# A change to a kernel

A Trainium2 kernel in Tile. Each change is traced through the code before it is run; then its result is given, and at the end why.

## The inputs

From the reference program:

~~~python
D_MODEL = 1024
BATCH = 1
SEQ = 1024
DEPTH = 1
DEC_BATCH = 8
DEC_SEQ = 1
PAST_LEN = 8192
PAGE_SIZE = 128
D_A = D_MODEL
CHUNK = 128
N_GROUPS_A = D_A // CHUNK
GD_A = D_A // N_GROUPS_A
D_B = D_MODEL
POOL_WINDOWS = (2, 4, 8, 16)
N_GROUPS_B = len(POOL_WINDOWS)
GD_B = D_B // N_GROUPS_B
POOL_BUF = max(POOL_WINDOWS) - 1
PLE_DIM = 256
EPS = 1e-6
SPLITS = (D_A, 2 * D_A, 3 * D_A, 3 * D_A + D_B, 3 * D_A + 2 * D_B, 3 * D_A + 2 * D_B + D_MODEL)
D_IN = 3 * D_A + 2 * D_B + 2 * D_MODEL
kernel_name = "gated_chunk_gmlp_pool_hybrid_step"
_drawn_inputs = setup_inputs
def setup_inputs(seed: int = 0) -> dict:
    key = jax.random.key(seed)
    ks = jax.random.split(key, 32)
    f32 = jnp.float32
    nrm = lambda k, shape, s: jax.random.normal(k, shape, f32) * s
    return {
        "x_prompt": nrm(ks[0], (BATCH, SEQ, D_MODEL), 1.0),
        "x_sample": nrm(ks[1], (DEC_BATCH, DEC_SEQ, D_MODEL), 1.0),
        "state_pool": nrm(ks[2], (DEPTH, DEC_BATCH, POOL_BUF, D_B), 1.0),
        "p_prompt": nrm(ks[3], (DEPTH, BATCH, SEQ, PLE_DIM), 1.0),
        "p_sample": nrm(ks[4], (DEPTH, DEC_BATCH, DEC_SEQ, PLE_DIM), 1.0),
        "pre_g": 1.0 + nrm(ks[5], (DEPTH, D_MODEL), 0.02),
        "w_in": nrm(ks[6], (DEPTH, D_MODEL, D_IN), D_MODEL ** -0.5),
        "ln_g": 1.0 + nrm(ks[7], (DEPTH, D_A), 0.02),
        "ln_b": nrm(ks[8], (DEPTH, D_A), 0.02),
        "w_s": nrm(ks[9], (DEPTH, N_GROUPS_A, CHUNK, CHUNK), CHUNK ** -0.5),
        "b_s": 1.0 + nrm(ks[10], (DEPTH, N_GROUPS_A, CHUNK), 0.02),
        "w_pool": nrm(ks[11], (DEPTH, N_GROUPS_B, GD_B, GD_B), GD_B ** -0.5),
        "pool_scale": 1.0 + nrm(ks[12], (DEPTH, D_B), 0.02),
        "w_pa": nrm(ks[13], (DEPTH, D_A, D_MODEL), D_A ** -0.5),
        "w_pb": nrm(ks[14], (DEPTH, D_B, D_MODEL), D_B ** -0.5),
        "w_out": nrm(ks[15], (DEPTH, D_MODEL, D_MODEL), D_MODEL ** -0.5),
        "post_g": 1.0 + nrm(ks[16], (DEPTH, D_MODEL), 0.02),
        "w_ple": nrm(ks[17], (DEPTH, PLE_DIM, D_MODEL), PLE_DIM ** -0.5),
        "w_pg": nrm(ks[18], (DEPTH, D_MODEL, D_MODEL), D_MODEL ** -0.5),
        "ple_in_g": 1.0 + nrm(ks[19], (DEPTH, D_MODEL), 0.02),
        "ple_out_g": 1.0 + nrm(ks[20], (DEPTH, D_MODEL), 0.02),
    }
def setup_inputs(seed=0):
    import zlib
    import numpy as np
    out = dict(_drawn_inputs(seed))
    spreads = {}
    factors = {'ln_g': 8.01,
     'ln_b': 8.462,
     'b_s': 33.898,
     'pool_scale': 23.579,
     'post_g': 13.128,
     'ple_in_g': 29.597,
     'ple_out_g': 19.795}
    for name, (base, spread) in spreads.items():
        noise = np.random.default_rng([zlib.crc32(name.encode()), seed]).standard_normal(out[name].shape)
        drawn = base * np.exp(spread * noise) if base else spread * noise
        out[name] = __import__('jax').numpy.asarray(drawn.astype(out[name].dtype))
    for name, factor in factors.items():
        out[name] = (out[name] * factor).astype(out[name].dtype)
    return out
~~~

## The kernel

This version passes the check below. Lines that stand in the diff are not repeated here, as marked.

~~~python
from contextlib import ExitStack
import concourse.bass as bass
import concourse.tile as tile
from concourse import mybir
from concourse._compat import with_exitstack
from concourse.masks import make_identity
F32 = mybir.dt.float32
F32R = mybir.dt.float32r
BF16 = mybir.dt.bfloat16
AF = mybir.ActivationFunctionType
ALU = mybir.AluOpType
P = 128
D = 1024
NB = D // P
SEQ = 1024
NS = 8
T = SEQ + NS
NJ = 3
JW = T // NJ
HALF = 512
EPS = 1e-6
POOL_BUF = 15
WINDOWS = (2, 4, 8, 16)
PLE = 256
SLOTS = 52
U0, V0, ZA0, XB0, ZB0, GA0, GB0 = (i * D for i in range(7))
@with_exitstack
def tile_hybrid_step(
    ctx: ExitStack,
    tc: tile.TileContext,
    x_prompt, x_sample, state_pool, p_prompt, p_sample, pre_g, w_in, ln_g, ln_b,
    w_s, b_s, w_pool, pool_scale, w_pa, w_pb, w_out, post_g, w_ple, w_pg,
    ple_in_g, ple_out_g,
    y_prompt, y_sample, o_chunk_v, o_pool, o_schunk_v, o_spool,
):
    nc = tc.nc
    cpool = ctx.enter_context(tc.tile_pool(name="consts", bufs=1))
    spool = ctx.enter_context(tc.tile_pool(name="slots", bufs=SLOTS))
    small = ctx.enter_context(tc.tile_pool(name="small", bufs=48))
    psum = ctx.enter_context(tc.tile_pool(name="psum", bufs=8, space=bass.MemoryType.PSUM))
    x_prompt, p_prompt, y_prompt = x_prompt[0], p_prompt[0, 0], y_prompt[0]
    x_sample, p_sample, y_sample = x_sample[:, 0], p_sample[0, :, 0], y_sample[:, 0]
    w_in, w_pa, w_pb, w_out, w_ple, w_pg = w_in[0], w_pa[0], w_pb[0], w_out[0], w_ple[0], w_pg[0]
    w_s, b_s, w_pool, state = w_s[0], b_s[0], w_pool[0], state_pool[0]
    n_name = [0]
    def slot(name, shape=(P, T), dt=F32):
        n_name[0] += 1
        return spool.tile(list(shape), dt, tag="slot", name=f"{name}_{n_name[0]}", bufs=SLOTS,
                          padded_shape=None)
    def sm(name):
        n_name[0] += 1
        return small.tile([P, 1], F32, tag="sm", name=f"{name}_{n_name[0]}")
    def bank(name):
        n_name[0] += 1
        return psum.tile([P, 512], F32, tag="bank", name=f"{name}_{n_name[0]}")
    f32 = lambda ap: ap.bitcast(F32)
    def split(src, hi, lo):
        nc.scalar.activation(out=hi, in_=src, func=AF.Copy)
        nc.vector.tensor_tensor(out=lo, in0=src, in1=f32(hi), op=ALU.subtract)
    def dma(out, in_):
        nc.sync.dma_start(out=out, in_=in_)
    ident = cpool.tile([P, P], F32, tag="ident", name="ident")
    make_identity(nc, ident)
    mhalf = cpool.tile([P, 1], F32, tag="mhalf", name="mhalf")
    nc.gpsimd.memset(mhalf, -0.5)
    rc = cpool.tile([P, POOL_BUF], F32, tag="rc", name="rc")
    for j in range(POOL_BUF):
        nc.gpsimd.memset(rc[:, j : j + 1], 1.0 / (j + 1))
    junk = cpool.tile([P, D], BF16, tag="junk", name="junk")
    def rstd(parts, n=P):
        t = sm("ms")
        if len(parts) == 2:
            s = sm("ss")
            nc.gpsimd.tensor_tensor(out=s[:n], in0=parts[0][:n], in1=parts[1][:n], op=ALU.add)
        else:
            s = parts[0]
        nc.gpsimd.tensor_scalar(out=t[:n], in0=s[:n], scalar1=1.0 / D, scalar2=EPS,
                                op0=ALU.mult, op1=ALU.add)
        r = sm("rstd")
        nc.gpsimd.tensor_tensor(out=r[:n], in0=t[:n], in1=mhalf[:n], op=ALU.pow)
        return r
    def square_sum(src, n=P):
        s = sm("ssq")
        nc.scalar.activation(out=junk[:n, : src.shape[1]], in_=src, func=AF.Square, accum_out=s[:n])
        return s
    class Moving:
# ... lines 87 to 101 stand in the diff
        for k in range(w.nk):
            wh, wl = w.at(n, k)
            nc.tensor.matmul(ps, hi(k), wh, start=k == 0, stop=False)
            nc.tensor.matmul(ps, hi(k), wl, start=False, stop=False)
            nc.tensor.matmul(ps, lo(k), wh, start=False, stop=k == w.nk - 1)
    def sample_matmul(st, w, n):
        ps = bank("sps")
        for k in range(w.nk):
            wh, wl = w.at(n, k)
            nc.tensor.matmul(ps, st[:, k, :], wh, start=k == 0, stop=False)
            nc.tensor.matmul(ps, st[:, k, :], wl, start=False, stop=k == w.nk - 1)
        low = slot("slow", (P, HALF))
        nc.scalar.activation(out=low[:NS, :], in_=ps[32 : 32 + NS, :], func=AF.Copy)
        full = slot("sfull", (P, HALF))
        nc.vector.tensor_tensor(out=full[:NS, :], in0=ps[:NS, :], in1=low[:NS, :], op=ALU.add)
        return full
    def transposed_split(ps, gain, hi, lo):
        if gain is None:
            nc.scalar.activation(out=hi, in_=ps, func=AF.Copy)
            nc.vector.tensor_tensor(out=lo, in0=ps, in1=f32(hi), op=ALU.subtract)
        else:
            nc.scalar.activation(out=hi, in_=ps, func=AF.Copy, scale=gain)
            nc.vector.scalar_tensor_tensor(out=lo, in0=ps, scalar=gain, in1=f32(hi),
                                           op0=ALU.mult, op1=ALU.subtract)
    def transpose_pair(srcs, hi, lo, t0, gains, nk):
        n = len(srcs) * P
        for k2 in range(0, nk, 2):
            ps = bank("pst")
            for kk in range(2):
                for i, s in enumerate(srcs):
                    o = kk * n + i * P
                    nc.tensor.transpose(ps[:, o : o + P], s[:, (k2 + kk) * P : (k2 + kk + 1) * P], ident)
            for kk in range(2):
                k = k2 + kk
                transposed_split(ps[:, kk * n : (kk + 1) * n], gains[k],
                                 hi[k][:, t0 : t0 + n], lo[k][:, t0 : t0 + n])
    def sample_stationary(src, gains, nk):
        st = slot("sst", (P, nk, P), F32R)
        nc.gpsimd.memset(f32(st), 0.0)
        for k4 in range(0, nk, 4):
            m = min(4, nk - k4)
            ps = bank("psst")
            for kk in range(m):
                nc.tensor.transpose(ps[:, kk * P : (kk + 1) * P],
                                    src[:, (k4 + kk) * P : (k4 + kk + 1) * P], ident)
            for kk in range(m):
# ... lines 148 to 207 stand in the diff
        nm = sm("nmean")
        nc.gpsimd.tensor_scalar(out=nm[:n], in0=s[:n], scalar1=-1.0 / D, scalar2=None, op0=ALU.mult)
        ssq = sm("vssq")
        nc.scalar.activation(out=junk[:n], in_=v[:n], func=AF.Square, bias=nm[:n], accum_out=ssq[:n])
        r = rstd([ssq], n)
        nc.vector.tensor_scalar(out=v[:n], in0=v[:n], scalar1=nm[:n], scalar2=r[:n],
# ... lines 214 to 260 stand in the diff
                             start=True, stop=True)
# ... lines 262 to 295 stand in the diff
            self.src, self.nk, self.rhs, self.done = src, nk, rhs, done
    def start_load(u):
        u.raw = slot("wraw", (P, u.nk, P))
        dma(u.raw, u.src.rearrange("(k p) m -> p k m", p=P))
    def start_split(u):
        u.hi = slot("whi", (P, u.nk, P), F32R)
        u.lo = slot("wlo", (P, u.nk, P), F32R)
        split(u.raw, u.hi, u.lo)
    def products(u):
        hi, lo = u.rhs()
        ps = [bank("acc") for _ in range(NJ)]
        for k in range(u.nk):
            for i, (w, x) in enumerate(((u.hi, hi), (u.hi, lo), (u.lo, hi))):
                for j in range(NJ):
                    nc.tensor.matmul(ps[j][:, :JW], w[:, k, :], x[k][:, j * JW : (j + 1) * JW],
                                     start=k == 0 and i == 0, stop=k == u.nk - 1 and i == 2)
        return [p[:, :JW] for p in ps]
    def js(t, j):
        return t[:, j * JW : (j + 1) * JW]
    def activated(ps, func, name):
        t = slot(name)
        for j in range(NJ):
            nc.scalar.activation(out=js(t, j), in_=ps[j], func=func)
        return t
    def mul(out, a, b):
        nc.vector.tensor_tensor(out=out, in0=a, in1=b, op=ALU.mult)
    def split_tile(src, name):
        hi, lo = slot(name + "h", dt=F32R), slot(name + "l", dt=F32R)
        split(src, hi, lo)
        return hi, lo
    x_rhs = lambda: (xh, xl)
    inp = lambda c0, b: w_in[:, c0 + b * P : c0 + (b + 1) * P]
    gates = {}
    ya_h, ya_l = [None] * NB, [None] * NB
    yb_h, yb_l = [None] * NB, [None] * NB
    m1 = [None] * NB
    def do_u(b):
        def done(ps):
            gates["u", b] = activated(ps, AF.Gelu_apprx_tanh, "u")
        return Unit(inp(U0, b), NB, x_rhs, done)
    def do_za(b):
        def done(ps):
            z = activated(ps, AF.Silu, "za")
            g = gates.pop(("u", b))
            mul(g, g, z)
            mul(g, g, smix[b])
            ya_h[b], ya_l[b] = split_tile(g, "ya")
        return Unit(inp(ZA0, b), NB, x_rhs, done)
    def do_gate(c0, b, key):
        def done(ps):
            gates[key, b] = activated(ps, AF.Sigmoid, key)
        return Unit(inp(c0, b), NB, x_rhs, done)
    def do_pa(b):
        def done(ps):
            m1[b] = gates.pop(("ga", b))
            for j in range(NJ):
                mul(js(m1[b], j), ps[j], js(m1[b], j))
# ... lines 353 to 358 stand in the diff
            levels = w.bit_length() - 1
            if b == 0:
                st = slot("state", (P, D))
                dma(st[: NS * POOL_BUF], state.rearrange("b r d -> (b r) d"))
                state_sb["s"] = st
                state_sb["tail"] = slot("tail", (P, D))
            if b % 2 == 0:
                m = small.tile([P, NS], F32, tag="mask", name=f"mask{b}", bufs=2)
                nc.gpsimd.memset(m, 1.0)
                nc.gpsimd.affine_select(out=m, in_=m, pattern=[[-POOL_BUF, NS]], compare_op=ALU.is_ge,
                                        fill=0.0, base=w - 1 - POOL_BUF, channel_multiplier=1)
                nc.gpsimd.affine_select(out=m, in_=m, pattern=[[POOL_BUF, NS]], compare_op=ALU.is_ge,
                                        fill=0.0, base=POOL_BUF - 1, channel_multiplier=-1)
                state_sb["m"] = m
            x = activated(ps, AF.Copy, "xb")
            n = NS * POOL_BUF
# ... lines 375 to 383 stand in the diff
            for lev in range(levels):
                d = 1 << lev
                o = free.pop(0)
                nc.vector.tensor_tensor(out=o[:, d:SEQ], in0=s[:, d:SEQ], in1=s[:, : SEQ - d], op=ALU.add)
                nc.gpsimd.tensor_copy(out=o[:, :d], in_=s[:, :d])
                if s is not x:
                    free.append(s)
                s = o
            nc.vector.tensor_tensor(out=s[:, SEQ:T], in0=sp[:, :NS], in1=x[:, SEQ:T], op=ALU.add)
            fix = small.tile([P, POOL_BUF], F32, tag="fix", name=f"fix{b}", bufs=2)
            nc.vector.tensor_tensor(out=fix[:, : w - 1], in0=s[:, : w - 1], in1=rc[:, : w - 1], op=ALU.mult)
            nc.vector.scalar_tensor_tensor(out=s, in0=s, scalar=1.0 / w, in1=x,
                                           op0=ALU.mult, op1=ALU.subtract)
# ... lines 397 to 406 stand in the diff
            gates["zb", b] = activated(ps, AF.Silu, "zb")
        return Unit(inp(ZB0, b), NB, x_rhs, done)
    def do_mix(b):
        g, half = divmod(b, 2)
# ... lines 411 to 430 stand in the diff
    for b in range(NB):
# ... lines 432 to 568 stand in the diff
_OUTS = [((1, 1024, 1024), 'float32'), ((8, 1, 1024), 'float32'), ((1, 1, 128, 1024), 'float32'),
         ((1, 1, 15, 1024), 'float32'), ((1, 8, 1, 1024), 'float32'), ((1, 8, 15, 1024), 'float32')]
def kernel(**inputs):
    import numpy as _np
    import concourse.bacc as _bacc
    import concourse.tile as _tile
    from concourse import mybir as _mybir
    from concourse.bass_utils import run_bass_kernel_spmd as _run
    nc = _bacc.Bacc("TRN2", target_bir_lowering=False, num_devices=1, dynamic_dma_scratch_size=1024)
    arrays, args = {}, []
    for name in _INS:
        a = _np.ascontiguousarray(inputs[name])
        arrays[f"in_{name}_dram"] = a
        args.append(nc.dram_tensor(f"in_{name}_dram", a.shape, _mybir.dt.from_np(a.dtype), kind="ExternalInput").ap())
    for i, (shape, dtype) in enumerate(_OUTS):
        dt = _mybir.dt.from_np(_np.dtype(dtype))
        args.append(nc.dram_tensor(f"out_{i}_dram", shape, dt, kind="ExternalOutput").ap())
    with _tile.TileContext(nc) as tc:
        tile_hybrid_step(tc, *args)
    r = _run(nc, [arrays], core_ids=[0])
    return tuple(r.results[0][f"out_{i}_dram"] for i in range(len(_OUTS)))
~~~

## The check

Each version is built for the chip and then run in the instruction-level simulator with its race detector on. The run must end, and the outputs must be finite and agree with the reference within bounds. A version can fail by a data race, a semaphore race, a deadlock, NaN or inf, wrong values, a read of memory that it has not written, or a refusal by the build. The simulator fills memory that was never written with NaN and refuses most reads of bytes that still belong to an earlier tile. Tile gives a tile its slot at its first write; tiles of one tag take their slots in the order in which the code first writes them, while other ready work may be reordered; a deadlock over slots is found when the kernel is built. The race detector takes semaphore waits and drains, with what follows from them, as order. Queue order serves between TensorE's matmuls and transposes, except in the row-tile case below; on another engine it does not order a compute instruction's write after an earlier compute instruction's read, whatever the distance. It also counts as data races, when nothing orders them, two engines on one PSUM bank and 32-partition quadrant, reads included; two matmuls from different row tiles of one tiling mode into one bank and quadrant; and two Pool instructions in which different Q7 cores both read or both write the same 16 partitions, the cores being counted from each operand's start partition. A wait on an engine's compute instruction covers its earlier compute instructions. Most reads of SBUF or PSUM bytes last written under another tensor's name are refused, padding included.

## Change 1, to the kernel above

~~~diff
--- before.py
+++ after.py
@@ -87,15 +87,20 @@
         def __init__(self, src, nk, name):
             self.src, self.nk, self.name = src, nk, name
             self.raw, self.hi, self.lo = {}, {}, {}
-        def load(self, n):
+        def fetch(self, n):
             for kk in range(self.nk // 2):
-                r = slot(f"{self.name}raw", (P, 2, HALF))
+                r = self.raw[n, kk] = slot(f"{self.name}raw", (P, 2, HALF))
                 dma(r, self.src[kk * 2 * P : (kk + 1) * 2 * P, n * HALF : (n + 1) * HALF]
                     .rearrange("(k p) m -> p k m", p=P))
+        def cut(self, n):
+            for kk in range(self.nk // 2):
                 hi = slot(f"{self.name}hi", (P, 2, HALF), F32R)
                 lo = slot(f"{self.name}lo", (P, 2, HALF), F32R)
-                split(r, hi, lo)
+                split(self.raw.pop((n, kk)), hi, lo)
                 self.hi[n, kk], self.lo[n, kk] = hi, lo
+        def drop(self, n):
+            for kk in range(self.nk // 2):
+                del self.hi[n, kk], self.lo[n, kk]
         def at(self, n, k):
             return self.hi[n, k // 2][:, k % 2, :], self.lo[n, k // 2][:, k % 2, :]
     def token_matmul(ps, hi, lo, w, n):
@@ -148,60 +153,57 @@
                 transposed_split(ps[:, kk * P : kk * P + NS], gains[k4 + kk],
                                  st[:, k4 + kk, :NS], st[:, k4 + kk, 32 : 32 + NS])
         return st
-    def normed(src_dram, n=P):
+    def loaded(src_dram, n=P):
         xt = slot("x", (P, D))
         if n < P:
             nc.gpsimd.memset(xt, 0.0)
         dma(xt[:n], src_dram)
+        return xt
+    def norm(xt, n=P):
         r = rstd([square_sum(xt[:n], n)], n)
         nc.vector.tensor_scalar_mul(xt[:n], xt[:n], r[:n])
-        return xt
+    def x_pair(pair):
+        return [loaded(x_prompt[t * P : (t + 1) * P, :]) for t in (2 * pair, 2 * pair + 1)]
+    xts = {0: x_pair(0)}
     vecs = cpool.tile([P, P], F32, tag="vecs", name="vecs")
     nc.gpsimd.memset(vecs, 0.0)
-    for i, v in enumerate((pre_g, ple_in_g, pool_scale)):
+    for i, v in enumerate((pre_g, pool_scale)):
         dma(vecs[i * NB : (i + 1) * NB, :], v[0].rearrange("(k p) -> k p", p=P))
-    first = [normed(x_prompt[t * P : (t + 1) * P, :]) for t in range(2)]
     wv = Moving(w_in[:, V0 : V0 + D], NB, "wv")
+    wv.fetch(0)
+    xts[1] = x_pair(1)
+    for xt in xts[0]:
+        norm(xt)
     vps = bank("vecs")
     nc.tensor.transpose(vps[:, :P], vecs, ident)
-    gvec = cpool.tile([P, 3 * NB], F32, tag="gvec", name="gvec")
-    nc.vector.tensor_copy(gvec, vps[:, : 3 * NB])
+    gvec = cpool.tile([P, 2 * NB], F32, tag="gvec", name="gvec")
+    nc.vector.tensor_copy(gvec, vps[:, : 2 * NB])
     col = lambda i, k: gvec[:, i * NB + k : i * NB + k + 1]
     pre_cols = [col(0, k) for k in range(NB)]
-    ple_cols = [col(1, k) for k in range(NB)]
     xh = [slot("xh", dt=F32R) for _ in range(NB)]
     xl = [slot("xl", dt=F32R) for _ in range(NB)]
-    transpose_pair(first, xh, xl, 0, pre_cols, NB)
-    wv.load(0)
-    wv.load(1)
-    def spatial_weights():
-        ws = slot("ws", (P, NB, P))
-        dma(ws, w_s.rearrange("h t s -> t h s"))
-        w00 = cpool.tile([P, NB], F32, tag="w00", name="w00")
-        dma(w00, w_s[:, 0, 0].partition_broadcast(P))
+    def x_transposed(pair):
+        transpose_pair(xts.pop(pair), xh, xl, 2 * pair * P, pre_cols, NB)
+    def row_broadcast(src, name):
+        t = slot(name, (P, D))
+        dma(t, src.partition_broadcast(P))
+        return t
+    def spatial_weights(ws, w00):
         diag = cpool.tile([P, NB, NS], F32, tag="diag", name="diag")
         for h in range(NB):
             nc.gpsimd.tensor_scalar(out=diag[:, h, :], in0=ident[:, :NS], scalar1=w00[:, h : h + 1],
                                     scalar2=None, op0=ALU.mult)
         nc.gpsimd.affine_select(out=ws, in_=ws, pattern=[[0, NB], [-1, P]], compare_op=ALU.is_ge,
                                 fill=0.0, base=0, channel_multiplier=1)
-        wh = slot("wsh", (P, NB, P), F32R)
-        wl = slot("wsl", (P, NB, P), F32R)
+        tiles = []
         for h4 in range(0, NB, 4):
+            w = slot("wst", (P, 4, 2, P), F32R)
             ps = bank("psw")
             for i in range(4):
                 nc.tensor.transpose(ps[:, i * P : (i + 1) * P], ws[:, h4 + i, :], ident)
-            split(ps.rearrange("p (h t) -> p h t", t=P), wh[:, h4 : h4 + 4, :], wl[:, h4 : h4 + 4, :])
-        return wh, wl, diag
-    def row_broadcast(src, name):
-        t = slot(name, (P, D))
-        dma(t, src.partition_broadcast(P))
-        return t
-    lng = row_broadcast(ln_g[0], "lng")
-    lnb = row_broadcast(ln_b[0], "lnb")
-    bsb = row_broadcast(b_s.rearrange("h t -> (h t)"), "bsb")
-    smix = None
-    wsh = wsl = diag = None
+            split(ps.rearrange("p (h t) -> p h t", t=P), w[:, :, 0, :], w[:, :, 1, :])
+            tiles.append(w)
+        return tiles, diag
     def layernorm(v, sums, n=P):
         s = sm("vsum")
         nc.gpsimd.tensor_tensor(out=s[:n], in0=sums[0][:n], in1=sums[1][:n], op=ALU.add)
@@ -214,47 +216,51 @@
                                 op0=ALU.add, op1=ALU.mult)
         nc.vector.tensor_tensor(out=v[:n], in0=v[:n], in1=lng[:n], op=ALU.mult)
         nc.vector.tensor_tensor(out=v[:n], in0=v[:n], in1=lnb[:n], op=ALU.add)
-    def v_half(t, n, v, sums):
+    vt, vsums, vhi, vlo = {}, {}, {}, {}
+    def v_half(t, n):
+        if n == 0:
+            vt[t], vsums[t] = slot("v", (P, D)), []
         ps = bank("v")
         cols = slice(t * P, (t + 1) * P)
         token_matmul(ps, lambda k: xh[k][:, cols], lambda k: xl[k][:, cols], wv, n)
         s = sm("vs")
-        nc.scalar.activation(out=v[:, n * HALF : (n + 1) * HALF], in_=ps, func=AF.Gelu_apprx_tanh,
-                             accum_out=s)
-        sums.append(s)
-    def v_finish(t, v, sums):
-        layernorm(v, sums)
+        nc.scalar.activation(out=vt[t][:, n * HALF : (n + 1) * HALF], in_=ps,
+                             func=AF.Gelu_apprx_tanh, accum_out=s)
+        vsums[t].append(s)
+    def v_finish(t):
+        v = vt[t]
+        layernorm(v, vsums[t])
         if t == NB - 1:
             dma(o_chunk_v[0, 0], v)
-        hi = slot("vh", (P, D), F32R)
-        lo = slot("vl", (P, D), F32R)
-        split(v, hi, lo)
-        return hi, lo
-    def spatial(t, hi, lo):
-        for h4 in range(0, NB, 4):
-            ps = bank("mix")
-            for h in range(h4, h4 + 4):
-                o = ps[:, (h - h4) * P : (h - h4 + 1) * P]
-                c = slice(h * P, (h + 1) * P)
-                nc.tensor.matmul(o, hi[:, c], wsh[:, h, :], start=True, stop=False)
-                nc.tensor.matmul(o, hi[:, c], wsl[:, h, :], start=False, stop=False)
-                nc.tensor.matmul(o, lo[:, c], wsh[:, h, :], start=False, stop=True)
-            for h in range(h4, h4 + 4):
-                nc.vector.tensor_tensor(out=smix[h][:, t * P : (t + 1) * P],
-                                        in0=ps[:, (h - h4) * P : (h - h4 + 1) * P],
-                                        in1=bsb[:, h * P : (h + 1) * P], op=ALU.add)
-    def sample_v(xst):
-        v = slot("sv", (P, D))
-        nc.gpsimd.memset(v, 0.0)
-        sums = []
-        for n in range(2):
-            full = sample_matmul(xst, wv, n)
-            s = sm("svs")
-            nc.scalar.activation(out=v[:NS, n * HALF : (n + 1) * HALF], in_=full[:NS, :],
-                                 func=AF.Gelu_apprx_tanh, accum_out=s[:NS])
-            sums.append(s)
-        layernorm(v, sums, NS)
-        dma(o_schunk_v[0, :, 0], v[:NS])
+        vhi[t], vlo[t] = slot("vh", (P, D), F32R), slot("vl", (P, D), F32R)
+        split(v, vhi[t], vlo[t])
+    def spatial(pair):
+        for h in range(NB):
+            w = wst[h // 4][:, h % 4]
+            ps = bank("mix").rearrange("p (t c s) -> p t c s", t=2, c=2)
+            c = slice(h * P, (h + 1) * P)
+            for i in range(2):
+                t = 2 * pair + i
+                nc.tensor.matmul(ps[:, i], vhi[t][:, c], w, start=True, stop=False)
+                nc.tensor.matmul(ps[:, i, 0], vlo[t][:, c], w[:, 0], start=False, stop=True)
+            o = smix[h][:, 2 * pair * P : (2 * pair + 2) * P].rearrange("p (t s) -> p t s", t=2)
+            nc.vector.tensor_tensor(out=o, in0=ps[:, :, 0], op=ALU.add,
+                                    in1=bsb[:, c].unsqueeze(1).to_broadcast([P, 2, P]))
+            nc.vector.tensor_tensor(out=o, in0=ps[:, :, 1], in1=o, op=ALU.add)
+    sv, sv_sums = [], []
+    def sample_v(n):
+        if n == 0:
+            sv.append(slot("sv", (P, D)))
+            nc.gpsimd.memset(sv[0], 0.0)
+        full = sample_matmul(xst, wv, n)
+        s = sm("svs")
+        nc.scalar.activation(out=sv[0][:NS, n * HALF : (n + 1) * HALF], in_=full[:NS, :],
+                             func=AF.Gelu_apprx_tanh, accum_out=s[:NS])
+        sv_sums.append(s)
+    def sample_finish():
+        layernorm(sv[0], sv_sums, NS)
+        dma(o_schunk_v[0, :, 0], sv[0][:NS])
+    def sample_spatial(v):
         ps = bank("smix")
         for h in range(NB):
             nc.tensor.matmul(ps[:, h * NS : (h + 1) * NS], v[:, h * P : (h + 1) * P], diag[:, h, :],
@@ -262,34 +268,62 @@
         for h in range(NB):
             nc.vector.tensor_scalar(out=smix[h][:, SEQ:T], in0=ps[:, h * NS : (h + 1) * NS],
                                     scalar1=bsb[:, h * P : h * P + 1], scalar2=None, op0=ALU.add)
-    waiting = []
-    sample_x = normed(x_sample, NS)
-    xst = None
-    for pair in range(NB // 2):
-        toks = (2 * pair, 2 * pair + 1)
-        vs = [(slot("v", (P, D)), []) for _ in toks]
-        if pair == 0:
-            nxt = [normed(x_prompt[t * P : (t + 1) * P, :]) for t in (2, 3)]
-        for t, (v, sums) in zip(toks, vs):
-            v_half(t, 0, v, sums)
-        if pair < NB // 2 - 1:
-            transpose_pair(nxt, xh, xl, (2 * pair + 2) * P, pre_cols, NB)
-            if pair < NB // 2 - 2:
-                nxt = [normed(x_prompt[t * P : (t + 1) * P, :]) for t in (2 * pair + 4, 2 * pair + 5)]
-        if pair == 0:
-            wsh, wsl, diag = spatial_weights()
-            smix = [slot("smix") for _ in range(NB)]
-            xst = sample_stationary(sample_x, pre_cols, NB)
-            for k in range(NB):
-                nc.gpsimd.tensor_copy(out=xh[k][:, SEQ:T], in_=f32(xst[:, k, :NS]))
-                nc.gpsimd.tensor_copy(out=xl[k][:, SEQ:T], in_=f32(xst[:, k, 32 : 32 + NS]))
-        for w in waiting:
-            spatial(*w)
-        for t, (v, sums) in zip(toks, vs):
-            v_half(t, 1, v, sums)
-        if pair == 1:
-            sample_v(xst)
-        waiting = [(t, *v_finish(t, v, sums)) for t, (v, sums) in zip(toks, vs)]
+    x_transposed(0)
+    wv.cut(0)
+    wv.fetch(1)
+    for xt in xts[1]:
+        norm(xt)
+    ws = slot("ws", (P, NB, P))
+    dma(ws, w_s.rearrange("h t s -> t h s"))
+    w00 = cpool.tile([P, NB], F32, tag="w00", name="w00")
+    dma(w00, w_s[:, 0, 0].partition_broadcast(P))
+    lng = row_broadcast(ln_g[0], "lng")
+    lnb = row_broadcast(ln_b[0], "lnb")
+    bsb = row_broadcast(b_s.rearrange("h t -> (h t)"), "bsb")
+    xts[2] = x_pair(2)
+    v_half(0, 0)
+    v_half(1, 0)
+    x_transposed(1)
+    wv.cut(1)
+    v_half(2, 0)
+    v_half(3, 0)
+    wst, diag = spatial_weights(ws, w00)
+    v_half(0, 1)
+    v_half(1, 1)
+    for xt in xts[2]:
+        norm(xt)
+    for t in (0, 1):
+        v_finish(t)
+    v_half(2, 1)
+    v_half(3, 1)
+    x_transposed(2)
+    smix = [slot("smix") for _ in range(NB)]
+    spatial(0)
+    for t in (2, 3):
+        v_finish(t)
+    v_half(4, 0)
+    v_half(5, 0)
+    spatial(1)
+    xts[3] = x_pair(3)
+    sample_x = loaded(x_sample, NS)
+    for xt in xts[3]:
+        norm(xt)
+    norm(sample_x, NS)
+    v_half(4, 1)
+    v_half(5, 1)
+    x_transposed(3)
+    xst = sample_stationary(sample_x, pre_cols, NB)
+    for k in range(NB):
+        nc.gpsimd.tensor_copy(out=xh[k][:, SEQ:T], in_=f32(xst[:, k, :NS]))
+        nc.gpsimd.tensor_copy(out=xl[k][:, SEQ:T], in_=f32(xst[:, k, 32 : 32 + NS]))
+    for t in (4, 5):
+        v_finish(t)
+    for t in (6, 7):
+        v_half(t, 0)
+    spatial(2)
+    sample_v(0)
+    for t in (6, 7):
+        v_half(t, 1)
     units = []
     class Unit:
         def __init__(self, src, nk, rhs, done):
@@ -353,6 +387,15 @@
         return Unit(w_pa[:, b * P : (b + 1) * P], NB, lambda: (ya_h, ya_l), done)
     state_sb = {}
     q_h, q_l = {}, {}
+    later = []
+    def tail_of(b, x):
+        tail = state_sb["tail"]
+        ps = bank("tail")
+        nc.tensor.transpose(ps[:, :P], x[:, T - P : T], ident)
+        nc.scalar.activation(out=tail[96:P, b * P : (b + 1) * P], in_=ps[96:P, :P], func=AF.Copy)
+        if b == NB - 1:
+            dma(o_pool[0, 0], tail[P - NS - POOL_BUF : P - NS, :])
+            dma(o_spool[0, :, POOL_BUF - 1, :], tail[P - NS : P, :])
     def do_xb(b):
         def done(ps):
             w = WINDOWS[b // 2]
@@ -375,9 +418,7 @@
             sp = bank("state")
             nc.tensor.matmul(sp[:, :NS], state_sb["s"][:n, b * P : (b + 1) * P], state_sb["m"][:n, :],
                              start=True, stop=True)
-            nc.tensor.transpose(sp[:, P : 2 * P], x[:, T - P : T], ident)
-            nc.scalar.activation(out=state_sb["tail"][96:P, b * P : (b + 1) * P],
-                                 in_=sp[96:P, P : 2 * P], func=AF.Copy)
+            later.append(lambda: tail_of(b, x))
             s, free = x, [slot("win")]
             if levels > 1:
                 free.append(slot("win"))
@@ -397,10 +438,6 @@
             nc.vector.tensor_tensor(out=s[:, : w - 1], in0=fix[:, : w - 1], in1=x[:, : w - 1],
                                     op=ALU.subtract)
             q_h[b], q_l[b] = split_tile(s, "q")
-            if b == NB - 1:
-                tail = state_sb["tail"]
-                dma(o_pool[0, 0], tail[P - NS - POOL_BUF : P - NS, :])
-                dma(o_spool[0, :, POOL_BUF - 1, :], tail[P - NS : P, :])
         return Unit(inp(XB0, b), NB, x_rhs, done)
     def do_zb(b):
         def done(ps):
@@ -411,20 +448,34 @@
         def done(ps):
             z = gates.pop(("zb", b))
             for j in range(NJ):
-                nc.vector.scalar_tensor_tensor(out=js(z, j), in0=ps[j], scalar=col(2, b), in1=js(z, j),
+                nc.vector.scalar_tensor_tensor(out=js(z, j), in0=ps[j], scalar=col(1, b), in1=js(z, j),
                                                op0=ALU.mult, op1=ALU.mult)
             yb_h[b], yb_l[b] = split_tile(z, "yb")
         return Unit(w_pool[g][:, half * P : (half + 1) * P], 2,
                     lambda: ([q_h[2 * g], q_h[2 * g + 1]], [q_l[2 * g], q_l[2 * g + 1]]), done)
-    m_h, m_l = [None] * NB, [None] * NB
+    m_h, m_l = {}, {}
+    mst = {}
+    def m_split(b):
+        c, k = divmod(b, 4)
+        if not mst:
+            mst["t"] = slot("mst", (P, NB, P), F32R)
+            nc.gpsimd.memset(f32(mst["t"]), 0.0)
+        for q in range(4):
+            if k == 0 or (c, q) not in m_h:
+                m_h[c, q] = slot("mh", (P, 4, 2 * P), F32R)
+                m_l[c, q] = slot("ml", (P, 4, 2 * P), F32R)
+            split(m1[b][:, q * 2 * P : (q + 1) * 2 * P], m_h[c, q][:, k, :], m_l[c, q][:, k, :])
+        st = mst["t"]
+        split(m1[b][:, SEQ:T], st[:, b, :NS], st[:, b, 32 : 32 + NS])
+        m1[b] = None
     def do_pb(b):
         def done(ps):
             g = gates.pop(("gb", b))
             for j in range(NJ):
                 mul(js(g, j), ps[j], js(g, j))
             nc.vector.tensor_tensor(out=m1[b], in0=m1[b], in1=g, op=ALU.add)
-            if b == NB - 1:
-                m_h[b], m_l[b] = split_tile(m1[b], "m")
+            if b >= NB - 2:
+                m_split(b)
         return Unit(w_pb[:, b * P : (b + 1) * P], NB, lambda: (yb_h, yb_l), done)
     for q in range(0, NB, 2):
         units += [do_u(q), do_u(q + 1), do_za(q), do_za(q + 1)]
@@ -432,137 +483,209 @@
         units += [do_gate(GA0, b, "ga"), do_pa(b)]
     for g in range(0, NB, 2):
         units += [do_xb(g), do_xb(g + 1), do_zb(g), do_zb(g + 1), do_mix(g), do_mix(g + 1)]
-    for b in range(NB):
+    for b in range(NB - 2):
         units += [do_gate(GB0, b, "gb"), do_pb(b)]
+    for b in (NB - 2, NB - 1):
+        units.append(do_gate(GB0, b, "gb"))
+    for b in (NB - 2, NB - 1):
+        units.append(do_pb(b))
     wo = Moving(w_out, NB, "wo")
     LOAD, SPLIT = 2, 1
     for i in range(LOAD):
         start_load(units[i])
     for i in range(SPLIT):
         start_split(units[i])
+    for t in (6, 7):
+        v_finish(t)
+    sample_v(1)
+    sample_finish()
     for i, u in enumerate(units):
         if i + LOAD < len(units):
             start_load(units[i + LOAD])
         if i + SPLIT < len(units):
             start_split(units[i + SPLIT])
-        if i == 1:
-            for w in waiting:
-                spatial(*w)
+        if i == len(units) - 2:
+            for b in range(NB - 2):
+                m_split(b)
+            wo.fetch(0)
         if i == len(units) - 1:
-            for b in range(NB - 1):
-                m_h[b], m_l[b] = split_tile(m1[b], "m")
-            wo.load(0)
-        u.done(products(u))
+            wo.cut(0)
+        ps = products(u)
+        for f in later:
+            f()
+        later.clear()
+        u.done(ps)
         if i == 0:
             dma(o_spool[0, :, : POOL_BUF - 1, :], state[:, 1:, :])
-    postb = row_broadcast(post_g[0], "postb")
-    wo.load(1)
-    mst = slot("mst", (P, NB, P), F32R)
-    nc.gpsimd.memset(f32(mst), 0.0)
-    for k in range(NB):
-        nc.gpsimd.tensor_copy(out=mst[:, k, :NS], in_=f32(m_h[k][:, SEQ:T]))
-        nc.gpsimd.tensor_copy(out=mst[:, k, 32 : 32 + NS], in_=f32(m_l[k][:, SEQ:T]))
+            later.append(lambda: (spatial(3), sample_spatial(sv[0])))
     S = NB
-    groups = [(0, 1), (2, 3, S), (4, 5), (6, 7)]
     rows = lambda t: NS if t == S else P
     x_of = lambda t: x_sample if t == S else x_prompt[t * P : (t + 1) * P, :]
     y_of = lambda t: y_sample if t == S else y_prompt[t * P : (t + 1) * P, :]
-    h_of = {}
     wg = Moving(w_pg, NB, "wg")
-    for gi, group in enumerate(groups):
-        xs = {}
-        parts = {t: [] for t in group}
-        for t in group:
-            xs[t] = slot("xres", (P, D))
-            dma(xs[t][: rows(t)], x_of(t))
-            h_of[t] = slot("h", (P, D))
-        for n in range(2):
-            cols = slice(n * HALF, (n + 1) * HALF)
-            for t in group:
-                r = rows(t)
-                if t == S:
-                    ps = sample_matmul(mst, wo, n)
-                else:
-                    ps = bank("o")
-                    tok = slice(t * P, (t + 1) * P)
-                    token_matmul(ps, lambda k: m_h[k][:, tok], lambda k: m_l[k][:, tok], wo, n)
-                parts[t].append(square_sum(ps[:r, :HALF], r))
-                mul(h_of[t][:r, cols], ps[:r, :HALF], postb[:r, cols])
-            if gi == len(groups) - 1:
-                wg.load(n)
-        for t in group:
-            r = rows(t)
-            rs = rstd(parts[t], r)
-            nc.vector.scalar_tensor_tensor(out=h_of[t][:r], in0=h_of[t][:r], scalar=rs[:r],
-                                           in1=xs[t][:r], op0=ALU.mult, op1=ALU.add)
-    ph = [slot("ph", dt=F32R) for _ in range(2)]
-    pl = [slot("pl", dt=F32R) for _ in range(2)]
-    none = [None] * NB
-    for pair in range(NB // 2):
-        src = []
-        for t in (2 * pair, 2 * pair + 1):
-            pt = slot("p", (P, PLE))
-            dma(pt, p_prompt[t * P : (t + 1) * P, :])
-            src.append(pt)
-        transpose_pair(src, ph, pl, 2 * pair * P, none, 2)
-    psl = slot("psamp", (P, PLE))
-    nc.gpsimd.memset(psl, 0.0)
-    dma(psl[:NS], p_sample)
-    pst = sample_stationary(psl, none, 2)
     we = Moving(w_ple, 2, "we")
-    we.load(0)
-    we.load(1)
-    outb = row_broadcast(ple_out_g[0], "outb")
-    def gate_input(t):
+    postb = row_broadcast(post_g[0], "postb")
+    wo.fetch(1)
+    h_of, o_parts = {}, {}
+    def out_half(t, n):
+        r = rows(t)
+        cols = slice(n * HALF, (n + 1) * HALF)
+        if n == 0:
+            h_of[t], o_parts[t] = slot("h", (P, D)), []
+        if t == S:
+            ps = sample_matmul(mst["t"], wo, n)
+        else:
+            ps = bank("o")
+            tok = slice(t % 2 * P, (t % 2 + 1) * P)
+            token_matmul(ps, lambda k: m_h[k // 4, t // 2][:, k % 4, tok],
+                         lambda k: m_l[k // 4, t // 2][:, k % 4, tok], wo, n)
+        o_parts[t].append(square_sum(ps[:r, :HALF], r))
+        mul(h_of[t][:r, cols], ps[:r, :HALF], postb[:r, cols])
+    def out_finish(t):
+        r = rows(t)
+        xs = slot("xres", (P, D))
+        dma(xs[:r], x_of(t))
+        rs = rstd(o_parts[t], r)
+        nc.vector.scalar_tensor_tensor(out=h_of[t][:r], in0=h_of[t][:r], scalar=rs[:r], in1=xs[:r],
+                                       op0=ALU.mult, op1=ALU.add)
+    hn_of, ready = {}, {}
+    def gate_norm(t):
         r = rows(t)
         h = h_of[t]
         rs = rstd([square_sum(h[:r], r)], r)
-        hn = slot("hn", (P, D))
+        hn = hn_of[t] = slot("hn", (P, D))
         if t == S:
             nc.gpsimd.memset(hn, 0.0)
-        nc.vector.tensor_scalar_mul(hn[:r], h[:r], rs[:r])
+        nc.vector.scalar_tensor_tensor(out=hn[:r], in0=h[:r], scalar=rs[:r], in1=pleb[:r],
+                                       op0=ALU.mult, op1=ALU.mult)
+    def gate_input(t):
+        hn = hn_of.pop(t)
         if t == S:
-            return sample_stationary(hn, ple_cols, NB), None
+            ready[t] = sample_stationary(hn, [None] * NB, NB), None
+            return
         hi = slot("hth", (P, NB, P), F32R)
         lo = slot("htl", (P, NB, P), F32R)
         for k4 in range(0, NB, 4):
             ps = bank("pht")
-            for k in range(k4, k4 + 4):
-                nc.tensor.transpose(ps[:, (k - k4) * P : (k - k4 + 1) * P], hn[:, k * P : (k + 1) * P], ident)
-            for k in range(k4, k4 + 4):
-                transposed_split(ps[:, (k - k4) * P : (k - k4 + 1) * P], ple_cols[k], hi[:, k, :], lo[:, k, :])
-        return hi, lo
-    ready = {t: gate_input(t) for t in groups[0]}
-    for gi, group in enumerate(groups):
-        parts = {t: [] for t in group}
-        ge = {t: slot("ge", (P, D)) for t in group}
+            for k in range(4):
+                nc.tensor.transpose(ps[:, k * P : (k + 1) * P], hn[:, (k4 + k) * P : (k4 + k + 1) * P], ident)
+            split(ps.rearrange("p (k t) -> p k t", t=P), hi[:, k4 : k4 + 4], lo[:, k4 : k4 + 4])
+        ready[t] = hi, lo
+    ph, pl = [None] * 2, [None] * 2
+    def embedding_inputs():
+        praw = slot("p", (P, NB, P)), slot("p", (P, NB, P))
+        psl = slot("psamp", (P, PLE))
+        nc.gpsimd.memset(psl, 0.0)
+        for i in range(2):
+            dma(praw[i], p_prompt[:, i * P : (i + 1) * P].rearrange("(t p) c -> p t c", p=P))
+        dma(psl[:NS], p_sample)
+        we.fetch(0)
+        we.fetch(1)
+        for i in range(2):
+            ph[i], pl[i] = slot("ph", dt=F32R), slot("pl", dt=F32R)
+            for t4 in range(0, NB, 4):
+                ps = bank("pp")
+                for t in range(4):
+                    nc.tensor.transpose(ps[:, t * P : (t + 1) * P], praw[i][:, t4 + t, :], ident)
+                c = slice(t4 * P, (t4 + 4) * P)
+                split(ps, ph[i][:, c], pl[i][:, c])
+        st = sample_stationary(psl, [None] * 2, 2)
+        we.cut(0)
+        we.cut(1)
+        return st
+    ge, g_parts = {}, {}
+    def gate_half(t, n):
+        r = rows(t)
+        cols = slice(n * HALF, (n + 1) * HALF)
+        if n == 0:
+            ge[t], g_parts[t] = slot("ge", (P, D)), []
+        hi, lo = ready[t]
+        if t == S:
+            pe = sample_matmul(pst, we, n)
+            pg = sample_matmul(hi, wg, n)
+        else:
+            pg, pe = bank("pg"), bank("pe")
+            tok = slice(t * P, (t + 1) * P)
+            token_matmul(pe, lambda k: ph[k][:, tok], lambda k: pl[k][:, tok], we, n)
+            token_matmul(pg, lambda k: hi[:, k, :], lambda k: lo[:, k, :], wg, n)
+        g = ge[t][:r, cols]
+        nc.scalar.activation(out=g, in_=pg[:r, :HALF], func=AF.Sigmoid)
+        mul(g, pe[:r, :HALF], g)
+        g_parts[t].append(square_sum(g, r))
+        mul(g, g, outb[:r, cols])
+    def gate_finish(t):
+        r = rows(t)
+        rs = rstd(g_parts[t], r)
+        g = ge.pop(t)
         for n in range(2):
             cols = slice(n * HALF, (n + 1) * HALF)
-            for t in group:
-                r = rows(t)
-                hi, lo = ready[t]
-                if t == S:
-                    pg = sample_matmul(hi, wg, n)
-                    pe = sample_matmul(pst, we, n)
-                else:
-                    pg, pe = bank("pg"), bank("pe")
-                    tok = slice(t * P, (t + 1) * P)
-                    token_matmul(pg, lambda k: hi[:, k, :], lambda k: lo[:, k, :], wg, n)
-                    token_matmul(pe, lambda k: ph[k][:, tok], lambda k: pl[k][:, tok], we, n)
-                g = ge[t][:r, cols]
-                nc.scalar.activation(out=g, in_=pg[:r, :HALF], func=AF.Sigmoid)
-                mul(g, pe[:r, :HALF], g)
-                parts[t].append(square_sum(g, r))
-                mul(g, g, outb[:r, cols])
-            if n == 0 and gi + 1 < len(groups):
-                for t in groups[gi + 1]:
-                    ready[t] = gate_input(t)
-        for t in group:
-            r = rows(t)
-            rs = rstd(parts[t], r)
-            nc.vector.scalar_tensor_tensor(out=ge[t][:r], in0=ge[t][:r], scalar=rs[:r],
-                                           in1=h_of[t][:r], op0=ALU.mult, op1=ALU.add)
-            dma(y_of(t), ge[t][:r])
+            nc.vector.scalar_tensor_tensor(out=g[:r, cols], in0=g[:r, cols], scalar=rs[:r],
+                                           in1=h_of[t][:r, cols], op0=ALU.mult, op1=ALU.add)
+            dma(y_of(t)[:, cols], g[:r, cols])
+    for t in range(NB):
+        out_half(t, 0)
+        if t == 1:
+            wo.cut(1)
+    out_half(S, 0)
+    wo.drop(0)
+    wg.fetch(0)
+    pleb = row_broadcast(ple_in_g[0], "pleb")
+    for t in range(2):
+        out_half(t, 1)
+    wg.cut(0)
+    for t in range(2):
+        out_finish(t)
+    for t in range(2):
+        gate_norm(t)
+    for t in (2, 3):
+        out_half(t, 1)
+    for t in range(2):
+        gate_input(t)
+    for t in (4, 5, S):
+        out_half(t, 1)
+    for t in (2, 3):
+        out_finish(t)
+    pst = embedding_inputs()
+    outb = row_broadcast(ple_out_g[0], "outb")
+    for t in (6, 7):
+        out_half(t, 1)
+    for t in (S, 4, 5):
+        out_finish(t)
+    wg.fetch(1)
+    for t in (0, 1):
+        gate_half(t, 0)
+    wg.cut(1)
+    for t in (6, 7):
+        out_finish(t)
+    for t in (2, 3, S):
+        gate_norm(t)
+    for t in (2, 3, S):
+        gate_input(t)
+    for t in (2, 3, S):
+        gate_half(t, 0)
+    for t in (0, 1):
+        gate_half(t, 1)
+        gate_finish(t)
+    for t in (4, 5):
+        gate_norm(t)
+    for t in (4, 5):
+        gate_input(t)
+    for t in (2, 3, S):
+        gate_half(t, 1)
+        gate_finish(t)
+    for t in (6, 7):
+        gate_norm(t)
+    gate_half(4, 0)
+    for t in (6, 7):
+        gate_input(t)
+    gate_half(5, 0)
+    for t in (4, 5):
+        gate_half(t, 1)
+        gate_finish(t)
+    for t in (6, 7):
+        for n in range(2):
+            gate_half(t, n)
+        gate_finish(t)
 _INS = ['x_prompt', 'x_sample', 'state_pool', 'p_prompt', 'p_sample', 'pre_g', 'w_in', 'ln_g', 'ln_b',
         'w_s', 'b_s', 'w_pool', 'pool_scale', 'w_pa', 'w_pb', 'w_out', 'post_g', 'w_ple', 'w_pg',
         'ple_in_g', 'ple_out_g']
~~~

### Trace

1. The hunks.
- `Moving.load` becomes `fetch`/`cut`/`drop`; tag `slot`, (P,2,HALF) tiles.
- `loaded`/`norm`; `gvec` shrinks to 2*NB columns; `wst` tiles (P,4,2,P) F32R.
- `v_half`, `v_finish`, new `spatial(pair)` with one `mix` bank per head; `sample_v(n)`.
- New order of the v phase.
- `tail_of` deferred through `later`, own `tail` bank.
- `col(2,b)` becomes `col(1,b)`; `m_split` with `mh`/`ml` (P,4,256) and `mst`.
- Unit order, unit loop, output and gate phases reordered; `pleb`, `praw`.

2. Sizes and indices. A slot is T*4 = 4128 bytes. `wst`, `mh`, `ml` and `praw` are each 1024 elements, 4096 bytes. `vecs` rows 0-7 hold `pre_g` and rows 8-15 hold `pool_scale`, so `col(1, b)` is column 8+b, `pool_scale`. `ple_in_g` now enters through `pleb` in `gate_norm`.

3. Accumulation in `spatial`. `ps` is (P,t=2,c=2,s=128), 512 fp32, one bank. Do two groups in one bank clear each other's bits?
- i=0: `ps[:, 0]` (columns 0-255) with `start=True` clears the bank's bits and writes hi·wh and hi·wl. `ps[:, 0, 0]` (0-127) with `start=False` finds its bits set and adds lo·wh.
- i=1: `start=True` clears the bits again. The Trainium skill, "PSUM — Partial Sum Buffer", states that only bits are cleared and data stays. Group 0 issues no further matmul, so columns 0-255 survive. Columns 256-383 then accumulate on bits that this group set.
- The two vector ops each take one PSUM input, `ps[:, :, 0]` then `ps[:, :, 1]`. The result is hi·wh + lo·wh + bias + hi·wl.
- `smix[h]` columns 0-1023 are written by pairs 0-3 and 1024-1031 by `sample_spatial`.

4. Order of `smix` against its first reader. Units 0-3 are u0, u1, za0, za1. The lambda is appended after `u.done` at i=0 and runs at i=1. `mul(g, g, smix[b])` first runs at i=2. `v_finish(6)`, `v_finish(7)` and `sample_finish()` precede the loop. That closes it.

5. `tail_of`. `b` and `x` belong to each `done` call, so each lambda keeps its own. For b=7 the xb unit is followed by a zb unit, which flushes `later`. `x` is never the output of a window level, because `if s is not x` keeps it out of `free`. `tail[96:P]` is filled for all eight blocks before the DMAs read rows 105-119 and 120-127.

6. `m_split` and `out_half`. There are 16+16+24+16 = 72 units; the last four are gb6, gb7, pb6, pb7. At i=70, `m_split(0..5)` reads finished `m1[0..5]`. b=0 creates c=0 tiles and b=4 creates c=1 tiles; b=6 and b=7 write k=2 and k=3 in `done`. The reader `m_h[k // 4, t // 2][:, k % 4, tok]` for t=5, k=6 is tile (1,2), row 2, columns 128-255, token 640 onward. `mst` is zeroed by the memset before the splits.

7. Slot count, v phase, limit 52. A write that finds no slot blocks later first writes of the tag, so live tiles are counted in code order.
- After `wv.cut(0)`: xh/xl 16, wv0 8, xts1 2 = 26. `fetch(1)` 30; ws, lng, lnb, bsb 34; xts2 36; v0, v1 38.
- `x_transposed(1)` 36; `cut(1)` adds 8 and frees 4 raws, 40; v2, v3 42; `wst` +2, ws freed, 43.
- `v_finish(0)`, `v_finish(1)`: each adds vh, vl and frees v, 45. `x_transposed(2)` 43.
- `spatial(0)`: seven smix give 50, with vh/vl 0,1 live; the eighth is first written after their last matmuls, so 47.
- `v_finish(2,3)` 49; v4, v5 51; `spatial(1)` 47; xts3, sample_x 50; `x_transposed(3)` 48; `xst` 49, sample_x freed, 48.
- `v_finish(4,5)` 50; v6, v7 52; `spatial(2)` needs no new slot and frees 4, 48.
- `sample_v(0)`: sv 49; wv0 (last reader) goes, 41; then slow, sfull 43; they go, 41.
- Two wraw, whi, wlo, one raw freed: 44; `v_finish(6)`, `v_finish(7)` 46, peak 47; in `sample_v(1)` wv1 and xst go, 37, before slow, sfull 39; these go, then lng, lnb: 35.
The peak equals 52 and does not pass it.

8. Slot count, unit loop. The ga/pa part holds x 16, ya 16, m1 up to 8 and about 6 weight tiles: 46-47. The pool part holds x 16, m1 8, state and tail 2, at g=6 yb 12, weights 6: 44, plus x, two win, q_h, q_l and the previous q pair. At xb7, x6 is freed by the `tail_of` flush; x7, win, win give 49 with q6; one win is dead when q_h, q_l come: 50. At i=70 x is freed after gb7: yb 16, m1 8, gb 2, weights about 4 = 30. `m_split(0)` adds 9 and frees 1, 38; after b=3, 35; b=4 peak 43; after b=5, 41. `wo.fetch(0)` 45. At i=71, after pb6 frees its weights, gb6 and m1[6], about 41; `cut(0)` peaks near 46. Lines 375-383 are only partly printed.

9. Slot count, output phase. Start: m 16, mst, wo0 8, postb, wo1 raw 4 = 30.
- h0, h1 32; `wo.cut(1)` 36; h2-h7 42; h_S with slow, sfull 45; wo0 freed, 35.
- `wg.fetch(0)`, pleb 40; `wg.cut(0)` 44 once pair-0 `m` tiles remain counted, 40 without them (their last reader is `out_half(1,1)`).
- hn0, hn1 42; pair 1 freed 38; `gate_input(0,1)` 40; pair 2 and mst freed, 35.
- `embedding_inputs`: psl, praw 2, we raw 2: 40; ph/pl net +2; pst net 0; `we.cut` net +2: 44; outb 45.
- `out_half(6,7)` frees pair 3, wo1 and postb: 32. `wg.fetch(1)`, ge0, ge1, `cut(1)`: 42; groups 2, 3, S add 5 ready tiles and 3 ge: 50, with slow/sfull for S. `pe` full stays live while `pg` needs slow, sfull: ge_S is first written after these, so 49+3 = 52 at most. Tokens 0 and 1 then close and free; the group 2, 3, S closes after `gate_input` of 4 and 5.
Tight, yet not above 52.

10. Tag `sm`, 48 buffers. The long-lived entries are `vsums` (at most about 6) and `o_parts` (9 plus a few). The rest die within their call, so the live count stays far below 48.

11. PSUM banks, 8. A unit holds 3 `acc`. At i=1 the `mix` banks come while 3 `acc` wait on `u.done`; each `mix` bank is freed by vector ops placed before that `done`, and five remain to rotate. `pg, pe = bank, bank` is written pe first, which only sets slot order.

12. New operands. `split(ps.rearrange(...), w[:, :, 0, :], w[:, :, 1, :])` writes F32R into SBUF from one PSUM input. The moving operand `w` is (P,2,128), contiguous 256 columns. `hn` for S is zeroed by the memset before `hn[:r]` is written and transposed whole. The DMA `w00` and the `praw` DMA keep partitions in dim 0; `praw` runs are 512 bytes. ScalarE and VectorE reads of one bank in `split` are chained by `in1=f32(hi)`. In `gate_half`, `mul(g, pe, g)` reads a different bank from the sigmoid.

13. Weighing. No certain fault was found. The riskiest new access is the shared `mix` bank in `spatial`, closed by the order `start=True` for i=1 coming after the last matmul of i=0. The residual risk is a slot deadlock at build, since the count reaches exactly 52 at v6/v7 and near `gate_half(S, 0)`; by these counts both points resolve. The forecast is a pass.

Verdict before the run: it passes the check (chance of passing: 66 in 100).

### Result

The version passed the check.

## Why change 1 passed

A near version deadlocked:

~~~text
DeadlockException: Deadlock detected!
Tile sfull_198_1036 (needed by I-1037, InstTensorTensor from kernel.py::121) is waiting for a slot of tag 'slot' of pool 'slots' (bufs=52); all of that tag's slots are held by bsb_57_227, lnb_56_225, lng_55_223, slow_197_1034, smix_118_613, smix_119_614, smix_120_615, smix_121_616, smix_122_617, smix_123_618, smix_124_619, smix_125_620, sst_180_939, sv_195_1015, v_146_709, v_149_737, vh_188_996, vh_194_1012, wst_84_407, wst_86_415, wvhi_36_181, wvhi_38_185, wvhi_40_189, wvhi_42_193, wvhi_70_325, wvhi_72_329, wvhi_74_333, wvhi_76_337, wvlo_37_182, wvlo_39_186, wvlo_41_190, wvlo_43_194, wvlo_71_ [cut]
[cut]
~~~

From that version to this one (the hunks that bear on the fault; one other is left out):

~~~diff
--- before.py
+++ after.py
@@ -217,22 +217,22 @@
         nc.vector.tensor_tensor(out=v[:n], in0=v[:n], in1=lng[:n], op=ALU.mult)
         nc.vector.tensor_tensor(out=v[:n], in0=v[:n], in1=lnb[:n], op=ALU.add)
-    vt, vsums, vhi = {}, {}, {}
+    vt, vsums, vhi, vlo = {}, {}, {}, {}
     def v_half(t, n):
         if n == 0:
-            vt[t], vsums[t] = slot("v", (P, D), F32R), []
+            vt[t], vsums[t] = slot("v", (P, D)), []
         ps = bank("v")
         cols = slice(t * P, (t + 1) * P)
         token_matmul(ps, lambda k: xh[k][:, cols], lambda k: xl[k][:, cols], wv, n)
         s = sm("vs")
-        nc.scalar.activation(out=f32(vt[t])[:, n * HALF : (n + 1) * HALF], in_=ps,
+        nc.scalar.activation(out=vt[t][:, n * HALF : (n + 1) * HALF], in_=ps,
                              func=AF.Gelu_apprx_tanh, accum_out=s)
         vsums[t].append(s)
     def v_finish(t):
-        v = f32(vt[t])
+        v = vt[t]
         layernorm(v, vsums[t])
         if t == NB - 1:
             dma(o_chunk_v[0, 0], v)
-        vhi[t] = slot("vh", (P, D), F32R)
-        split(v, vhi[t], vt[t])
+        vhi[t], vlo[t] = slot("vh", (P, D), F32R), slot("vl", (P, D), F32R)
+        split(v, vhi[t], vlo[t])
     def spatial(pair):
         for h in range(NB):
@@ -243,24 +243,22 @@
                 t = 2 * pair + i
                 nc.tensor.matmul(ps[:, i], vhi[t][:, c], w, start=True, stop=False)
-                nc.tensor.matmul(ps[:, i, 0], vt[t][:, c], w[:, 0], start=False, stop=True)
+                nc.tensor.matmul(ps[:, i, 0], vlo[t][:, c], w[:, 0], start=False, stop=True)
             o = smix[h][:, 2 * pair * P : (2 * pair + 2) * P].rearrange("p (t s) -> p t s", t=2)
             nc.vector.tensor_tensor(out=o, in0=ps[:, :, 0], op=ALU.add,
                                     in1=bsb[:, c].unsqueeze(1).to_broadcast([P, 2, P]))
             nc.vector.tensor_tensor(out=o, in0=ps[:, :, 1], in1=o, op=ALU.add)
-        for t in (2 * pair, 2 * pair + 1):
-            del vt[t], vhi[t]
-    def sample_v():
-        v = slot("sv", (P, D))
-        nc.gpsimd.memset(v, 0.0)
-        sums = []
-        for n in range(2):
-            full = sample_matmul(xst, wv, n)
-            s = sm("svs")
-            nc.scalar.activation(out=v[:NS, n * HALF : (n + 1) * HALF], in_=full[:NS, :],
-                                 func=AF.Gelu_apprx_tanh, accum_out=s[:NS])
-            sums.append(s)
-        layernorm(v, sums, NS)
-        dma(o_schunk_v[0, :, 0], v[:NS])
-        return v
+    sv, sv_sums = [], []
+    def sample_v(n):
+        if n == 0:
+            sv.append(slot("sv", (P, D)))
+            nc.gpsimd.memset(sv[0], 0.0)
+        full = sample_matmul(xst, wv, n)
+        s = sm("svs")
+        nc.scalar.activation(out=sv[0][:NS, n * HALF : (n + 1) * HALF], in_=full[:NS, :],
+                             func=AF.Gelu_apprx_tanh, accum_out=s[:NS])
+        sv_sums.append(s)
+    def sample_finish():
+        layernorm(sv[0], sv_sums, NS)
+        dma(o_schunk_v[0, :, 0], sv[0][:NS])
     def sample_spatial(v):
         ps = bank("smix")
@@ -321,7 +319,8 @@
     for t in (4, 5):
         v_finish(t)
-    sv = sample_v()
     for t in (6, 7):
         v_half(t, 0)
+    spatial(2)
+    sample_v(0)
     for t in (6, 7):
         v_half(t, 1)
@@ -499,5 +498,6 @@
     for t in (6, 7):
         v_finish(t)
-    spatial(2)
+    sample_v(1)
+    sample_finish()
     for i, u in enumerate(units):
         if i + LOAD < len(units):
@@ -707,5 +707,5 @@
         dt = _mybir.dt.from_np(_np.dtype(dtype))
         args.append(nc.dram_tensor(f"out_{i}_dram", shape, dt, kind="ExternalOutput").ap())
-    with _tile.TileContext(nc, linearize=True) as tc:
+    with _tile.TileContext(nc) as tc:
         tile_hybrid_step(tc, *args)
     r = _run(nc, [arrays], core_ids=[0])
~~~

The tightest place is tag `slot`, 52 buffers of `spool`. The rule comes from the check's statement on Tile and from the message: a tile takes its slot at its first write, in code order within a tag, and waits while all are held.

The near version called `sv = sample_v()` right after `v_finish` of tokens 4 and 5, and `spatial(2)` much later. The holders add up to 52:
- `bsb`, `lnb`, `lng`: 3
- `smix`: 8
- `wst`: 2
- `wvhi`/`wvlo`: 16
- `sst`, `sv`, `slow`: 3
- two `v` and two `vh`: 4, likely tokens 4 and 5, with `v` holding the low part
- likely `xh`/`xl`, in the cut text: 16

So `sfull_198_1036` was the 53rd tile.

The `slow` and `sfull` lines stand here unchanged; the order protects them. `v_half(t, 0)` for tokens 6 and 7 brings the count to 52. `spatial(2)` takes no slot and frees four `vh`/`vl` tiles, leaving 48. `sample_v(0)` then needs `sv`: 49. Its matmuls are the last readers of the first half of `wv` (8 tiles) and come before `slow` is first written, so the count falls to 41; `slow` and `sfull` make 43 and die within the call, which leaves 41. `gate_half(S, 0)` also peaks at exactly 52.

The near version also had `linearize=True`, which likely kept later slot-free work from running early. Each edit alone: not run.

On a chip. No chip run of this version is shown, and a pass in the simulator leaves that open.

The trace in hindsight. Step 7 decided it: the recount gives the same 52, 48, 41. Step 9's 49+3 = 52 at `gate_half(S, 0)` also holds. Three counts ran high. Step 8's 49 and 50 at `xb7` keep six weight tiles, but when `u.done` runs, `products` has already read that unit's pair and three are left, and the state tile has had its last reader before the win tiles come: 45 and 46. Step 8's "46-47" sums to 16+16+8+6 = 46. Step 9's "h_S with slow, sfull 45" is not reached, because the matmuls of `out_half(S, 0)` are the last readers of wo0 and come before `slow` is first written, and `slow` is dead before `h_of[S]` is first written. Step 13 ranked the `mix` bank riskiest, while the near version failed on slots, its residual doubt. The pass settles that doubt for the build and the `mix` accumulation for the simulator only. Step 8's last sentence is false: the hunk `@@ -375,9 +418,7 @@` prints lines 375-383 in full. Step 10's "The rest die within their call" is false for `g_parts` and `sv_sums`, which outlive their calls, though the count stays far below 48.

To carry over. When a change reorders phases that share one pool tag, count the live tiles at each first write in code order, including short-lived helpers such as `slow` and `sfull`. At a full count, check that what frees slots comes before the next first write and needs no slot itself before it frees one.
